# A change to a kernel

A Trainium2 kernel in raw Bass. Each change is traced through the code before it is run; then its result is given, and at the end why.

## The inputs

From the reference program:

~~~python
D_MODEL = 1024
BATCH = 1
SEQ = 256
DEPTH = 1
MEM_LEN = 256
NORM_EPS = 1e-6
A_GROUPS = ((128, 1), (512, 4), (2048, 16))
A_N_GROUPS = len(A_GROUPS)
A_HEADS = 4
A_HEAD_DIM = 128
A_WIDTH = A_HEADS * A_HEAD_DIM
BLOCK = 128
R_HEAD = 64
R_HEADS = 8
R_WIDTH = R_HEADS * R_HEAD
R_DECAY_LORA = 64
R_AAA_LORA = 64
R_GATE_LORA = 128
R_GN_EPS = 64e-5
C_HEADS = 4
C_HEAD_DIM = 128
C_WIDTH = C_HEADS * C_HEAD_DIM
ROPE_THETA = 500000.0
ROT_DIM = A_HEAD_DIM // 4
N_BRANCH = 3
BRANCH_WIDTH = 512
N_EXPERTS = 32
TOP_K = 4
D_FF = D_MODEL
SWIGLU_ALPHA = 1.702
SWIGLU_LIMIT = 7.0
MOE_ROWS = 256
A_QKV_COLS = A_N_GROUPS * A_WIDTH
R_COLS = 3 * R_WIDTH + R_DECAY_LORA + R_AAA_LORA + R_GATE_LORA
R_SPLITS = (R_WIDTH, 2 * R_WIDTH, 3 * R_WIDTH, 3 * R_WIDTH + R_DECAY_LORA,
            3 * R_WIDTH + R_DECAY_LORA + R_AAA_LORA)
GATE_COLS = N_BRANCH * D_MODEL
OFF_AQ = 0
OFF_AK = OFF_AQ + A_QKV_COLS
OFF_AV = OFF_AK + A_QKV_COLS
OFF_R = OFF_AV + A_QKV_COLS
~~~

The reference program's inputs, by name, type and shape:

~~~text
x: float32 [1, 256, 1024]
mem: float32 [1, 256, 1024]
positions: int32 [1, 256]
norm_mix: float32 [1, 1024]
w_in: float32 [1, 1024, 9984]
b_gate: float32 [1, 3072]
a_q_gain: float32 [1, 128]
a_k_gain: float32 [1, 128]
r_mu: float32 [1, 1792]
r_w0: float32 [1, 512]
r_w2: float32 [1, 64, 512]
r_a0: float32 [1, 512]
r_a2: float32 [1, 64, 512]
r_g2: float32 [1, 128, 512]
r_k_k: float32 [1, 512]
r_k_a: float32 [1, 512]
r_r_k: float32 [1, 8, 64]
r_ln_w: float32 [1, 512]
r_ln_b: float32 [1, 512]
mem_norm: float32 [1, 1024]
w_mem_kv: float32 [1, 1024, 1024]
c_q_gain: float32 [1, 128]
c_k_gain: float32 [1, 128]
w_branch: float32 [1, 3, 512, 1024]
w_out: float32 [1, 1024, 1024]
norm_ffn: float32 [1, 1024]
router_w: float32 [1, 1024, 32]
router_b: float32 [1, 32]
exp_w1: float32 [1, 32, 1024, 2048]
exp_b1: float32 [1, 32, 2048]
exp_w2: float32 [1, 32, 1024, 1024]
exp_b2: float32 [1, 32, 1024]
~~~

## The kernel

This version passes the check below. Parts that the changes do not touch are left out, as marked.

~~~python
import math
from contextlib import ExitStack
import concourse.bass as bass
from concourse import mybir
# ... lines 5 to 10 stand in the diff
P = 128
D = 1024
T = 256
NT = T // P
KC = D // P
W = 512
HEADS, HD = 4, 128
# ... lines 18 to 41 left out
OFF_CQ = OFF_R + R_COLS
OFF_GATE = OFF_CQ + W
# ... lines 44 to 53 left out
ORDER = [("vec", 0), ("normx", 0), ("rz", 0), ("angle", 0), ("rz", 1), ("rz", 2), ("rz", 3), ("normm", 0), ("kk_raw", 0), ("lora", 0),
# ... lines 55 to 58 left out
         ("av", 1), ("seq", 0), ("attn_s", 1), ("seq", 1), ("attn_t", 1), ("seq", 2), ("aq", 2), ("seq", 3), ("ak", 2),
         ("gn", 0), ("av", 2), ("gn2", 0), ("attn_s", 2), ("gates", (1, 0)), ("gates", (1, 1)), ("attn_t", 2),
         ("gates", (1, 2)), ("gates", (1, 3)), ("outA", 0), ("gates", (0, 0)), ("gates", (0, 1)), ("gates", (0, 2)),
# ... lines 62 to 77 stand in the diff
TURNS = GROUP * PIECES // SLOTS
QUADS = E // GROUP
def build(nc, A, out):
    ctx = ExitStack()
    with ctx:
        def sb(name, shape, dt=F32):
            return ctx.enter_context(nc.sbuf_tensor(name, shape, dt))
        sems = {}
        def S(name):
# ... lines 87 to 97 stand in the diff
        merged = sb("merged", [P, KC, T])
        EA = sb("EA", [P, 8, 1024])
        vecT = sb("vecT", [P, NROWS])
# ... lines 101 to 130 left out
            return rows[r0:r0 + n, :]
        def row_source(name):
# ... lines 133 to 139 stand in the diff
            return ap.rearrange("p (m t) -> p m t", t=CH)
        r_, k_, v_, bv = FA[:, 0, :], FA[:, 1, :], FA[:, 2, :], FA[:, 4, :]
        wag = FA[:, 3, 0:2 * T].rearrange("p (a t) -> p a t", t=T)
# ... lines 143 to 152 left out
        zq, zk = A1[:, 0, :].rearrange("p (t n) -> p t n", t=NT), A1[:, 1, :].rearrange("p (t n) -> p t n", t=NT)
        qT, kT = ch(A1[:, 2, :]), ch(A1[:, 3, :])
        vv, O = A1[:, 4, :].rearrange("p (t n) -> p t n", t=NT), A1[:, 5, :].rearrange("p (t n) -> p t n", t=NT)
# ... lines 156 to 171 stand in the diff
        def piece_no(g, j, s):
# ... lines 173 to 179 stand in the diff
        def products(eng, g, j, s):
            reached(eng, f"slot_used{piece_slot(j, s)}", piece_no(g, j, s) + 1)
        family = {"mT": "hT", "nT": "hT", "kt": "vt", "bt": "vt", "lak": "lab", "lrb": "lab", "lrk": "lab", "lw": "lora",
                  "la": "lora", "lg": "lora", "ck": "qk", "cq": "qk", "aq": "qk", "ak": "qk", "av": "cv", "ckT": "qkT",
                  "cqT": "qkT", "aqT": "qkT", "akT": "qkT", "bn": "gn", "gm": "gn", "gv": "gn"}
        ledger, by_kind, in_bank = {}, {}, []
        def Filled(kind):
            return S(f"{family.get(kind, kind)}_filled")
        def Drained(kind):
            return S(f"{family.get(kind, kind)}_drained")
        def filled(eng, kind, *idx):
            b, n = ledger[(kind, idx)]
            eng.wait_ge(Filled(kind), n)
            return banks[b]
        def drained(eng, kind, *idx):
            eng.wait_ge(Drained(kind), ledger[(kind, idx)][1])
# ... lines 196 to 198 left out
        def prob(g, t):
            if g < NG:
                nk = 128 * (t + 1)
# ... lines 202 to 207 left out
        def reached(eng, name, value):
            if not isinstance(value, int) or value > 0:
                eng.wait_ge(S(name), value)
# ... lines 211 to 224 left out
        xgT = EA[:, 3, 512:1024].rearrange("p (k c) -> p k c", c=CAP)
        glu, sig = EA[:, 4, 0:W], EA[:, 4, W:2 * W]
# ... lines 227 to 233 stand in the diff
        block = ctx.enter_context(nc.Block())
        @block.tensor
        def _(pe):
            mm = nc.tensor.matmul
            def claim(kind, *idx):
                b = len(in_bank) % 8
                if len(in_bank) >= 8:
                    drained(pe, in_bank[-8][0], *in_bank[-8][1])
                f = family.get(kind, kind)
                by_kind[f] = by_kind.get(f, 0) + 1
                ledger[(kind, idx)] = (b, by_kind[f])
                in_bank.append((kind, idx))
                return banks[b]
            def done(ins, kind):
                ins.then_inc(Filled(kind), 1)
            def vec(_):
                pe.wait_ge(S("ident_landed"), 16)
                pe.wait_ge(S("rows_landed"), 16 * len(ROWS))
                done(nc.tensor.transpose(claim("vec")[:, 0:NROWS], rows[0:NROWS, :], ident[0:NROWS, 0:NROWS]), "vec")
            def turn(kind, src, sem):
# ... lines 254 to 256 left out
            def turn_tile(kind, src, t):
                for half in range(2):
                    bank = claim(kind, t, half)
                    for j in range(4):
# ... lines 261 to 282 stand in the diff
                drained(pe, "rz", 13)
                for p in range(PAIRS):
                    for kind, lhs, rhs in (("lw", w2a[0:64, p * P:(p + 1) * P], wag[0:64, 0, :]),
# ... lines 286 to 297 stand in the diff
                        pe.wait_ge(S("rot_done"), srckind[1] * NT + t + 1)
                    else:
                        drained(pe, srckind[1], t)
                    bank = claim(kind, t)
                    for h in range(HEADS):
                        ins = nc.tensor.transpose(bank[:, h * P:(h + 1) * P], src[:, t, h * P:(h + 1) * P], ident)
                    done(ins, kind)
            def ck(_):
# ... lines 306 to 322 stand in the diff
            def kkn(_):
                pe.wait_ge(S("const_landed"), 16)
# ... lines 325 to 338 left out
            def tok(_):
# ... lines 340 to 347 left out
            def L(_):
# ... lines 349 to 368 left out
            def inv_b(l):
# ... lines 370 to 380 left out
            def seq(c):
# ... lines 382 to 423 left out
            def gn(_):
                for c in range(NCH):
                    drained(pe, "sY", c)
                for half in range(2):
                    done(mm(claim("gm", half)[:, :], cc("jblk"), yB[:, half * W:(half + 1) * W], start=True, stop=True), "gm")
            def gn2(_):
                pe.wait_ge(S("gnsq_ready"), 1)
# ... lines 431 to 443 stand in the diff
                        for t in range(NT):
                            pe.wait_ge(S("rot_done"), (g * 2 + i) * NT + t + 1)
                            bank = claim(kind, g, t)
# ... lines 447 to 462 left out
            def attn_t(g):
                for t, part, h0, nh, nk, k0 in tile_parts(g):
                    pr_, _ = prob(g, t)
                    pe.wait_ge(S("probs_ready"), NT * ORDER_ATTN.index(g) + t + 1)
# ... lines 467 to 473 left out
                for t in range(NT):
                    _, pt = prob(g, t)
                    parts = [p for p in tile_parts(g) if p[0] == t]
                    for p in parts:
                        drained(pe, "pT", g, t, p[1])
                    if g < NG:
                        for tt in range(NT):
                            drained(pe, "av", g, tt)
                    else:
                        for tt in range(NT):
                            drained(pe, "cv", tt)
# ... lines 485 to 493 left out
            def out_heads(n):
                for t in range(NT):
                    pe.wait_ge(S("o_ready"), NT * (n - 1) + t + 1)
                    bank = claim("oT", n, t)
                    for h in range(HEADS):
                        ins = nc.tensor.transpose(bank[:, h * P:(h + 1) * P], O[:, t, h * P:(h + 1) * P], ident)
# ... lines 500 to 510 stand in the diff
                        else:
# ... lines 512 to 523 stand in the diff
                                     start=(kc == 0), stop=(kc == KC - 1))
                        done(ins, "wo")
                        if t:
                            (turn_x, logits)[half](t - 1)
            def turn_x(t):
                for half in range(2):
                    drained(pe, "wo", t, half)
# ... lines 531 to 635 left out
        def _(dve):
# ... lines 637 to 640 left out
                ins.then_inc(S("dve_step"), 1)
                dve.wait_ge(S("dve_step"), steps[0])
# ... lines 643 to 648 stand in the diff
                drained(dve, "vec")
                link(ts(omm[:, :], vcol("r_mu", 0, 14), -1.0, 1.0, ALU.mult, ALU.add))
# ... lines 651 to 678 left out
            def scaled(name, src, dst, sem, i):
                dve.wait_ge(S("rstd_ready"), NORMS.index(name) + 1)
                for t in range(NT):
                    ts(dst[:, t, :], src[:, t, :], rst[:, i + t:i + t + 1], None, ALU.mult).then_inc(S(sem), 1)
            def turned(kind, gain, dst):
                for t in range(NT):
                    turned_tile(kind, gain, dst, t)
            def turned_tile(kind, gain, dst, t):
                for half in range(2):
                    ps = filled(dve, kind, t, half)
                    drain(tt(dst[:, 4 * half:4 * half + 4, t * P:(t + 1) * P],
                             ps[:, :].rearrange("p (a b) -> p a b", b=P),
# ... lines 691 to 704 stand in the diff
                    drain(stt(d, ps[:, 0:T - 1], vcol("r_mu", n), d, ALU.mult, ALU.add), "rz")
            def kk_raw(_):
                drained(dve, "rz", 13)
# ... lines 708 to 750 left out
            def ck(_):
# ... lines 752 to 754 left out
            def cq(_):
# ... lines 756 to 763 left out
            def attn_s(g):
                m_new, m_old = mx[:, g % 2, :, :], mx[:, (g + 1) % 2, :, :]
                n_at = ORDER_ATTN.index(g)
                for t in range(NT):
                    pr_, _ = prob(g, t)
                    parts = [p for p in tile_parts(g) if p[0] == t]
                    for _t, part, h0, nh, nk, k0 in parts:
# ... lines 771 to 777 left out
                        drained(dve, "sc", g, t, part)
# ... lines 779 to 785 left out
            def attn_t(g):
                n_at = ORDER_ATTN.index(g)
                for t in range(NT):
                    ps = filled(dve, "pv", g, t)
                    dve.wait_ge(S("probs_ready"), NT * n_at + t + 1)
                    if g in (0, NG):
                        if g == 0 and t == 0:
                            for tt_ in range(NT):
                                dve.wait_ge(S("oT_filled"), ledger[("oT", (1, tt_))][1])
# ... lines 795 to 806 left out
                        tt(o3, o3, each(mx[:, 3, t, :], HD), ALU.mult).then_inc(S("o_ready"), 1)
# ... lines 808 to 813 stand in the diff
                        tt(merged[:, c, :], ps[:, 0:T], sg[c % 2], ALU.mult).then_inc(S("pj_drained"), 1)
                    else:
                        tt(gp[c % 2], ps[:, 0:T], sg[c % 2], ALU.mult).then_inc(S("pj_drained"), 1)
                        dve.wait_ge(S("pj_drained"), ledger[("pj", (b, c))][1])
                        tt(merged[:, c, :], merged[:, c, :], gp[c % 2], ALU.add).then_inc(S("merged_ready"), 1)
            def L(_):
                for kind, dst, mask in (("lab", LabT, "strict"), ("lak", LakT, "strict"), ("lrb", LrbT, "incl"), ("lrk", LrkT, "incl")):
                    for half in range(2):
                        ps = filled(dve, kind, half)
                        s = slice(half * W, (half + 1) * W)
                        drain(tt(mm64(dst[:, s]), mm64(ps[:, :]), rep(cc(mask), 8), ALU.mult), kind)
# ... lines 825 to 833 left out
            def inv_b(l):
# ... lines 835 to 841 left out
            def seq(c):
# ... lines 843 to 863 left out
            def gn2(_):
# ... lines 865 to 875 left out
                dve.wait_ge(S("pj_filled"), ledger[("pj", (2, KC - 1))][1])
                tt(yT[:, :, :].rearrange("p a b -> p (a b)"), gnd, g_, ALU.mult).then_inc(S("yb_ready"), 1)
            def wo(_):
                for t in range(NT):
                    for half in range(2):
                        ps = filled(dve, "wo", t, half)
                        s = slice(half * W, (half + 1) * W)
                        drain(tt(x[:, t, s], x[:, t, s], ps[:, :], ALU.add), "wo")
# ... lines 884 to 887 left out
            def choose(t):
                dve.wait_ge(S("late_landed"), 16 * 5)
                dve.wait_ge(S("zero_ready"), 1)
                dve.wait_ge(S("rstd_ready"), NORMS.index(("ffn", t)) + 1)
# ... lines 892 to 905 left out
            stages = {"vec": vec, "normx": normx, "angle": angle, "normm": normm, "kk_raw": kk_raw, "rz": rz, "kk": kkn, "bonus": bonus, "tilde": tilde,
                      "ck": ck, "cq": cq, "attn_s": attn_s, "attn_t": attn_t, "gates": gates, "L": L, "inv_a": inv,
# ... lines 908 to 913 stand in the diff
                for t in range(NT):
# ... lines 915 to 917 left out
            for t in range(NT):
                dve.wait_ge(S("rstd_ready"), NORMS.index(("ffn", t)) + 1)
                drained(dve, "wo", t, 1)
                ts(xn[:, t, :], x[:, t, :], rst[:, 4 + t:5 + t], None, ALU.mult).then_inc(S("xn_ready"), 1)
# ... lines 922 to 1010 left out
        def _(act):
            a = nc.scalar
            def drain(ins, kind):
# ... lines 1014 to 1019 stand in the diff
            act.dma_start(posi[:, :], A["positions"].rearrange("o (t p) -> p (o t)", p=P), allow_slow_non_contiguous=True).then_inc(S("pos_landed"), 16)
            def squares(name, i, n, src, junk, wait=True):
                if NORMS.index(name):
                    act.wait_ge(S("squares_ready"), NORMS.index(name))
# ... lines 1024 to 1026 left out
            def vec(_):
                pass
            def normx(_):
                act.wait_ge(S("x_landed"), 16)
                squares("x", 0, NT, lambda t: x[:, t, :], lambda t: A1[:, 3 + t, :])
                act.dma_start(const[:, P:NCONST], A["consts"][:, P:NCONST]).then_inc(S("const_landed"), 16)
                for i, name in enumerate(("a_q_gain", "a_k_gain", "c_q_gain", "c_k_gain")):
                    act.dma_start(gains[:, i, :], A[name].to_broadcast([P, HD])).then_inc(S("gains_landed"), 16)
# ... lines 1035 to 1040 stand in the diff
                act.wait_ge(S("angle_ready"), 1)
                rs = A1[:, 5, 128:128 + NT * HALF].rearrange("p (t k) -> p t k", t=NT)
                rc = A1[:, 5, 192:192 + NT * HALF].rearrange("p (t k) -> p t k", t=NT)
# ... lines 1044 to 1046 left out
                a.activation(trig[:, :, ROT + HALF:2 * ROT], rs, ACT.Sin).then_inc(S("trig_ready"), 1)
            dst_rz = [ch(r_), ch(k_), ch(v_), wag]
# ... lines 1049 to 1056 stand in the diff
                drained(act, "rz", 13)
                a.activation(wag[0:64, 0, :], wag[0:64, 0, :], ACT.Tanh).then_inc(S("wlo_ready"), 1)
                a.activation(wag[:, 1, :], wag[:, 1, :], ACT.Sigmoid).then_inc(S("wlo_ready"), 1)
                for p in range(PAIRS):
                    ps = filled(act, "lw", p)
                    drain(a.activation(ch(sgw)[:, p, :], ps[:, 0:T], ACT.Sigmoid, bias=vcol("r_w0", p)), "lw")
                    ps = filled(act, "la", p)
                    drain(a.activation(ch(a_)[:, p, :], ps[:, 0:T], ACT.Sigmoid, bias=vcol("r_a0", p)), "la")
                    ps = filled(act, "lg", p)
                    drain(copy(ch(g_)[:, p, :], ps[:, 0:T]), "lg")
# ... lines 1067 to 1069 left out
            def ck(_):
# ... lines 1071 to 1076 left out
            def cv(_):
                for t in range(NT):
                    ps = filled(act, "cv", t)
                    drain(copy(vv[:, t, :], ps[:, :]), "cv")
            def evac_T(kind, idx, dst):
                t = idx[-1]
                ps = filled(act, kind, *idx)
                drain(copy(dst[:, :, t * P:(t + 1) * P], ps[:, :].rearrange("p (h k) -> p h k", k=P)), kind)
            def cq(_):
# ... lines 1086 to 1099 left out
            def attn_s(g):
# ... lines 1101 to 1114 left out
            def attn_t(g):
                for t, part, h0, nh, nk, k0 in tile_parts(g):
                    _, pt = prob(g, t)
                    ps = filled(act, "pT", g, t, part)
                    drain(copy(pt[:, h0:h0 + nh, :, :].rearrange("p h b k -> p (h b k)"), ps[:, 0:nh * nk]), "pT")
                if g == NG:
                    outs(1)
            def outs(n):
                for t in range(NT):
                    ps = filled(act, "oT", n, t)
                    if n == 2:
                        act.wait_ge(S("pj_filled"), ledger[("pj", (1, KC - 1))][1])
                    drain(copy(yT[:, :, t * P:(t + 1) * P], ps[:, :].rearrange("p (h k) -> p h k", k=P)), "oT")
            def gates(part):
# ... lines 1129 to 1134 stand in the diff
                    drain(a.activation(sg[c % 2], ps[:, 0:T], ACT.Sigmoid, bias=vcol("b_gate", 8 * b + c)), "gz")
            def tok(_):
                for kind, dst in (("vt", Vt), ("kt", Kt), ("bt", Bt)):
                    for half in range(2):
                        ps = filled(act, kind, half)
                        drain(copy(dst[:, half * W:(half + 1) * W], ps[:, :]), kind)
# ... lines 1141 to 1144 left out
            def av(g):
                for t in range(NT):
                    ps = filled(act, "av", g, t)
                    drain(copy(vv[:, t, :], ps[:, :]), "av")
            def inv(l):
                if l:
                    for half in range(2):
                        ps = filled(act, "iT", l, half)
                        drain(copy(Tm[:, half * W:(half + 1) * W], ps[:, :]), "iT")
            def gn2(_):
                drained(act, "gv", 1)
                a.activation(gnr, gnr, ACT.Sqrt).then_inc(S("gn_root"), 1)
            stages = {"vec": vec, "normx": normx, "angle": angle, "rz": rz, "lora": lora, "kk": kkn, "ck": ck, "cv": cv, "cq": cq,
# ... lines 1158 to 1163 stand in the diff
                for half in range(2):
                    drained(act, "wo", t, half)
# ... lines 1166 to 1169 left out
            def expert(g, j, n):
                k = GROUP * g + j
                for i, bank in enumerate((U0, U1)):
                    products(act, g, j, 2 * i + 1)
                    reached(act, "tu_filled", 2 * k)
                    copy(usb[:, i * W:(i + 1) * W], bank[:, :]).then_inc(S("u_evac"), 1)
# ... lines 1176 to 1179 left out
                copy(GTw, GB[:, 0:T]).then_inc(S("gt_evac"), 1)
                products(act, g, j, 5)
                copy(ysb, YB[:, :]).then_inc(S("y_evac"), 1)
            def serve(r):
                if isinstance(r, int):
                    act.wait_ge(S("gate_turned"), 1)
                    copy(GTw, GB[:, 0:T]).then_inc(S("gt_evac"), 1)
# ... lines 1187 to 1198 left out
        def _(pool):
# ... lines 1200 to 1210 left out
            def normx(_):
# ... lines 1212 to 1214 left out
            def ck(_):
                for t in range(NT):
                    root(8 + 4 * t, HEADS, HD)
            def cq(_):
# ... lines 1219 to 1265 left out
            def inv(l):
# ... lines 1267 to 1270 left out
                else:
                    pool.wait_ge(S("iT_filled"), ledger[("iT", (l, 1))][1])
# ... lines 1273 to 1287 left out
        def _(sp):
            sp.dma_start(x[:, :, :], A["x"].rearrange("o (t p) n -> p (o t) n", p=P)).then_inc(S("x_landed"), 16)
# ... lines 1290 to 1306 stand in the diff
                w2 = A["exp_w2"][0, bass.ds(e, 1), :, :].rearrange("o (k p) n -> p (o k) n", p=P)
# ... lines 1308 to 1327 stand in the diff
            sp.dma_start(b1raw.rearrange("p (q f) -> p q f", f=P),
# ... lines 1329 to 1339 stand in the diff
            def load_groups(r, first):
                with sp.Fori(first, QUADS) as g:
# ... lines 1342 to 1344 left out
            sp.wait_ge(S("flag_ready"), 1)
# ... lines 1346 to 1349 left out
            sp.wait_ge(S("all_added"), 1)
            sp.dma_start(out.rearrange("o (t p) n -> p (o t) n", p=P), x[:, :, :]).then_inc(S("out_written"), 16)
# ... lines 1352 to 1370 stand in the diff
    def put(name, val):
        a, n = CONST[name]
# ... lines 1373 to 1410 left out
~~~

## The check

Each version is built for the chip and then run in the instruction-level simulator with its race detector on. The run must end, and the outputs must be finite and agree with the reference within bounds. A version can fail by a data race, a semaphore race, a deadlock, NaN or inf, wrong values, a read of memory that it has not written, or a refusal by the build. The simulator fills memory that was never written with NaN and refuses most reads of bytes that still belong to an earlier tile. The race detector takes semaphore waits and drains, with what follows from them, as order. Queue order serves between TensorE's matmuls and transposes, except in the row-tile case below; on another engine it does not order a compute instruction's write after an earlier compute instruction's read, whatever the distance. It also counts as data races, when nothing orders them, two engines on one PSUM bank and 32-partition quadrant, reads included; two matmuls from different row tiles of one tiling mode into one bank and quadrant; and two Pool instructions in which different Q7 cores both read or both write the same 16 partitions, the cores being counted from each operand's start partition. A wait on an engine's compute instruction covers its earlier compute instructions. Most reads of SBUF or PSUM bytes last written under another tensor's name are refused, padding included.

## Change 1, to the kernel above

~~~diff
--- before.py
+++ after.py
@@ -5,6 +5,7 @@
 from concourse.alu_op_type import AluOpType as ALU
 import numpy as np
 F32 = mybir.dt.float32
+F32R = mybir.dt.float32r
 I32 = mybir.dt.int32
 ACT = mybir.ActivationFunctionType
 AX = mybir.AxisListType.X
@@ -62,16 +63,35 @@
          ("gates", (0, 3)), ("wo", 0)]
 NORMS = ["x", "mem"] + [("ck", t) for t in range(NT)] + [("cq", t) for t in range(NT)] + \
     [(k, g, t) for g in range(NG) for k in "qk" for t in range(NT)] + [("ffn", t) for t in range(NT)]
+def quarters(stage, arg):
+    return {"rz": 4 if arg != 3 else 2, "cq": 4, "aq": 4, "ak": 4, "av": 4, "gates": 2}.get(stage, 0)
 def weight_loads():
-    out = [("r", i) for i in range(4)] + [("mk", 0), ("mv", 0), ("cq", 0)]
+    lasts = {"ck": 5, "cv": 5, "gates": 3.3, "L": 4.5, "tok": 3, "attn_s": 3, "attn_t": 3, "inv_a": 1, "inv_b": 2, "seq": 2}
+    out, free, now, q = {}, [0.0] * RAW, 0.0, 0
     for st, a in ORDER:
-        if st in ("aq", "ak", "av"):
-            out += [(st, a)]
+        names = {"rz": [("r", a, h) for h in range(2 if a != 3 else 1)], "ck": [("mk", 0, 0), ("mk", 0, 1)],
+                 "cv": [("mv", 0, 0), ("mv", 0, 1)]}.get(st, [])
+        if st in ("cq", "aq", "ak", "av"):
+            names = [(st, a, 0), (st, a, 1)]
         if st == "gates":
-            b, part = a
-            out += {0: [("g0", b), ("wb", b)], 2: [("g1", b)]}.get(part, [])
-    return out + [("wo", 0), ("wo", 1)]
-RING = 4
+            names = [("g", a[0], a[1])] + ([("wb", a[0], a[1] // 2)] if a[1] % 2 == 0 else [])
+        takes = lasts.get(st, quarters(st, a))
+        for n, name in enumerate(names):
+            slot = free.index(min(free))
+            if name[0] in PLAIN:
+                out[name] = (None, slot)
+                free[slot] = now + takes * (2 if st == "gates" else 1)
+            else:
+                out[name] = (q, slot)
+                free[slot] = now + 2 * n - 2
+                q += 2
+        now += takes
+    return out
+PLAIN = ("mk", "mv", "wb")
+RAW = 3
+QUARTERS = 4
+FIRST_QUARTER = {o: sum(quarters(*p) for p in ORDER[:i]) for i, o in enumerate(ORDER)}
+NQ = sum(quarters(*o) for o in ORDER)
 PIECES = 6
 SLOTS = 8
 GROUP = 4
@@ -87,11 +107,19 @@
             if name not in sems:
                 sems[name] = ctx.enter_context(nc.semaphore(name))
             return sems[name]
+        with ExitStack() as until_experts:
+            def part(name, shape):
+                return until_experts.enter_context(nc.sbuf_tensor(name, shape, F32R))
+            w_hi, w_lo = part("w_hi", [P, QUARTERS, 1024]), part("w_lo", [P, QUARTERS, 1024])
+            until_experts.enter_context(nc.sbuf_tensor("raw_slot_0", [P, 2048], F32))
+            h_lo = part("h_lo", [P, KC, T])
         ring = sb("ring", [P, PIECES, 4096])
+        with ExitStack() as until_experts:
+            h_hi = part("h_hi", [P, KC, T])
+        xn = sb("xn", [P, NT, D])
         const = sb("const", [P, NCONST])
         gains = sb("gains", [P, 4, HD])
         x = sb("x", [P, NT, D])
-        hT = sb("hT", [P, KC, T])
         A1 = sb("A1", [P, 6, 1024])
         PY = sb("PY", [P, 4096])
         PP, yT = PY[:, 0:3072], PY[:, 3072:4096].rearrange("p (h t) -> p h t", t=T)
@@ -133,7 +161,7 @@
             if name == "r_r_k":
                 return A[name].rearrange("o (a c) b -> (o a) (c b)", c=2)
             return A[name].rearrange("o (a b) -> (o a) b", b=P)
-        FA = ring[:, RING:PIECES, :].rearrange("p a (b c) -> p (a b) c", c=1024)
+        FA = ring[:, 4:PIECES, :].rearrange("p a (b c) -> p (a b) c", c=1024)
         def ch(ap):
             return ap.rearrange("p (a t) -> p a t", t=T)
         def mm64(ap):
@@ -156,16 +184,33 @@
         hx = PP[:, 0:2048].rearrange("p (t n) -> p t n", t=NT)
         memx = A1[:, 0:2, :]
         rows = A1[:, 2, 0:P]
-        memT = merged
+        memT, h32 = merged, merged
         sg = [A1[:, 0, 0:T], A1[:, 0, T:2 * T]]
         gp = [A1[:, 1, 0:T], A1[:, 1, T:2 * T]]
         loads = weight_loads()
-        load_no = {n: i for i, n in enumerate(loads)}
-        base = [sum(1 for i in range(len(loads)) if i % RING == s) if s < RING else 0 for s in range(SLOTS)]
-        def weights(eng, name):
-            i = load_no[name]
-            eng.wait_ge(S(f"slot_landed{i % RING}"), 16 * (i // RING + 1))
-            return ring[:, i % RING, :]
+        raw_slots = [ring[:, 2, 0:2048], ring[:, 3, 0:2048], ring[:, 3, 2048:4096]]
+        wo_slots = [A1[:, 2:6, :].rearrange("p a b -> p (a b)"), ring[:, 3, :]]
+        raw_no, in_slot = {}, [0] * RAW
+        for name, (q, slot) in loads.items():
+            in_slot[slot] += 1
+            raw_no[name] = in_slot[slot]
+        quarter_of = {q + i: (name, i) for name, (q, slot) in loads.items() if q is not None for i in range(2)}
+        def raw(eng, name):
+            slot = loads[name][1]
+            eng.wait_ge(S(f"raw_landed{slot}"), 16 * raw_no[name])
+            return raw_slots[slot]
+        def raw_quarter(eng, q):
+            name, i = quarter_of[q]
+            w = raw(eng, name)
+            if name[0] in ("r", "g"):
+                return w.rearrange("p (k n) -> p k n", n=256)[:, :, i * P:(i + 1) * P]
+            return w[:, i * 1024:(i + 1) * 1024].rearrange("p (k n) -> p k n", n=W)
+        def part_quarter(parts, q):
+            name, i = quarter_of[q]
+            return parts[:, q % QUARTERS, :].rearrange("p (k n) -> p k n", n=P if name[0] in ("r", "g") else W)
+        quarter_done = {}
+        def quarter_used(eng, q):
+            eng.wait_ge(*quarter_done[q])
         slots = [ring[:, s, :] for s in range(PIECES)] + [A1[:, 2:6, :].rearrange("p a b -> p (a b)"), PY[:, :]]
         def piece_slot(j, s):
             return (PIECES * j + s) % SLOTS
@@ -173,7 +218,7 @@
             return TURNS * g + (PIECES * j + s) // SLOTS
         def piece(eng, g, j, s):
             i = piece_slot(j, s)
-            eng.wait_ge(S(f"slot_landed{i}"), 16 * base[i] + 16 * piece_no(g, j, s) + 16)
+            eng.wait_ge(S(f"slot_landed{i}"), 16 * piece_no(g, j, s) + 16)
             return slots[i]
         def piece_used(ins, j, s):
             ins.then_inc(S(f"slot_used{piece_slot(j, s)}"), 1)
@@ -227,7 +272,6 @@
         lin, actT = EA[:, 5, 0:W], EA[:, 5, W:2 * W]
         ysb = EA[:, 6, 0:W]
         usb = A1[:, 0, :]
-        xn = hT[:, :, :].rearrange("p a b -> p (a b)").rearrange("p (t n) -> p t n", t=NT)
         hnT = A1[:, 0:2, :].rearrange("p a (b t) -> p (a b) t", t=T)
         XG, U0, U1, TU, YB, C0, C1, GB = banks
         LO, HI = slice(0, CAP), slice(CAP, 2 * CAP)
@@ -261,22 +305,42 @@
                         c = 4 * half + j
                         ins = nc.tensor.transpose(bank[:, j * P:(j + 1) * P], src[:, t, c * P:(c + 1) * P], ident)
                     done(ins, kind)
-            def channel_chunk(bank, w, c, rhs, nk=KC, width=W):
-                for kc in range(nk):
-                    ins = mm(bank[:, 0:T], w[:, kc * width + c * P:kc * width + (c + 1) * P], rhs[:, kc, :],
-                             start=(kc == 0), stop=(kc == nk - 1))
-                return ins
+            def channel_quarter(kind, idx, q):
+                bank = claim(kind, *idx)
+                pe.wait_ge(S("w_lo_ready"), q + 1)
+                hi, lo = part_quarter(w_hi, q), part_quarter(w_lo, q)
+                for kc in range(KC):
+                    mm(bank[:, 0:T], hi[:, kc, :], h_hi[:, kc, :], start=(kc == 0), stop=False)
+                    mm(bank[:, 0:T], hi[:, kc, :], h_lo[:, kc, :], start=False, stop=False)
+                    ins = mm(bank[:, 0:T], lo[:, kc, :], h_hi[:, kc, :], start=False, stop=(kc == KC - 1))
+                done(ins, kind)
+                quarter_done[q] = (Filled(kind), ledger[(kind, tuple(idx))][1])
+            def token_quarters(kind, idx, q0):
+                tiles = [claim(kind, *idx, t) for t in range(NT)]
+                for q in range(q0, q0 + 4):
+                    pe.wait_ge(S("w_lo_ready"), q + 1)
+                    hi, lo = part_quarter(w_hi, q), part_quarter(w_lo, q)
+                    for t, bank in enumerate(tiles):
+                        for k in range(2):
+                            kc, ts_ = 2 * (q - q0) + k, slice(t * P, (t + 1) * P)
+                            mm(bank[:, :], h_hi[:, kc, ts_], hi[:, k, :], start=(kc == 0), stop=False)
+                            mm(bank[:, :], h_hi[:, kc, ts_], lo[:, k, :], start=False, stop=False)
+                            ins = mm(bank[:, :], h_lo[:, kc, ts_], hi[:, k, :], start=False, stop=(kc == KC - 1))
+                        if q == q0 + 3:
+                            done(ins, kind)
+                    if q < q0 + 3:
+                        quarters_used[0] += 1
+                        ins.then_inc(S("quarter_used"), 1)
+                        quarter_done[q] = (S("quarter_used"), quarters_used[0])
+                    else:
+                        quarter_done[q] = (Filled(kind), ledger[(kind, (*idx, NT - 1))][1])
+            quarters_used = [0]
             def rz(i):
                 if i == 0:
-                    for t in range(NT):
-                        for half in range(2):
-                            drained(pe, "hT", t, half)
-                w = weights(pe, ("r", i))
-                width = W if i < 3 else 256
-                for c in range(width // P):
-                    bank = claim("rz", 4 * i + c)
-                    ins = channel_chunk(bank, w, c, hT, width=width)
-                    done(ins, "rz")
+                    pe.wait_ge(S("h_lo_ready"), 4)
+                q = FIRST_QUARTER[("rz", i)]
+                for c in range(quarters("rz", i)):
+                    channel_quarter("rz", (4 * i + c,), q + c)
             def lora(_):
                 pe.wait_ge(S("lora_landed"), 48)
                 pe.wait_ge(S("wlo_ready"), 2)
@@ -286,12 +350,17 @@
                                            ("la", w2a[64:128, p * P:(p + 1) * P], wag[64:128, 0, :]),
                                            ("lg", g2w[:, p * P:(p + 1) * P], wag[:, 1, :])):
                         done(mm(claim(kind, p)[:, 0:T], lhs, rhs, start=True, stop=True), kind)
-            def token_tile(kind, t, src, w):
-                bank = claim(kind, t)
-                for kc in range(KC):
-                    ins = mm(bank[:, :], src[:, kc, t * P:(t + 1) * P], w[:, kc * W:(kc + 1) * W],
-                             start=(kc == 0), stop=(kc == KC - 1))
-                done(ins, kind)
+            def memory_tiles(kind, weight):
+                tiles = [claim(kind, t) for t in range(NT)]
+                for h in range(2):
+                    w = raw(pe, (weight, 0, h))
+                    for t, bank in enumerate(tiles):
+                        for k in range(4):
+                            kc = 4 * h + k
+                            ins = mm(bank[:, :], memT[:, kc, t * P:(t + 1) * P], w[:, k * W:(k + 1) * W],
+                                     start=(kc == 0), stop=(kc == KC - 1))
+                        if h:
+                            done(ins, kind)
             def heads_turn(kind, srckind, src):
                 for t in range(NT):
                     if srckind[0] == "A":
@@ -306,17 +375,11 @@
                 for t in range(NT):
                     for half in range(2):
                         drained(pe, "mT", t, half)
-                w = weights(pe, ("mk", 0))
-                for t in range(NT):
-                    token_tile("ck", t, memT, w)
+                memory_tiles("ck", "mk")
             def cv(_):
-                w = weights(pe, ("mv", 0))
-                for t in range(NT):
-                    token_tile("cv", t, memT, w)
+                memory_tiles("cv", "mv")
             def cq(_):
-                w = weights(pe, ("cq", 0))
-                for t in range(NT):
-                    token_tile("cq", t, hT, w)
+                token_quarters("cq", (), FIRST_QUARTER[("cq", 0)])
             def ckq_T(_):
                 heads_turn("ckT", ("C", "ck"), zk)
                 heads_turn("cqT", ("C", "cq"), zq)
@@ -431,13 +494,7 @@
                 for half in range(2):
                     done(mm(claim("gv", half)[:, :], cc("jblk"), gnq[:, half * W:(half + 1) * W], start=True, stop=True), "gv")
             def az(kind, g):
-                w = weights(pe, (kind, g))
-                for t in range(NT):
-                    bank = claim(kind, g, t)
-                    for kc in range(KC):
-                        ins = mm(bank[:, :], hT[:, kc, t * P:(t + 1) * P], w[:, kc * W:(kc + 1) * W],
-                                 start=(kc == 0), stop=(kc == KC - 1))
-                    done(ins, kind)
+                token_quarters(kind, (g,), FIRST_QUARTER[(kind, g)])
             def attn_s(g):
                 if g < NG:
                     for i, (kind, src) in enumerate((("aqT", zq), ("akT", zk))):
@@ -500,11 +557,9 @@
                     done(ins, "oT")
             def gates(part):
                 b, i = part
-                wb = weights(pe, ("wb", b))
-                wg = weights(pe, (f"g{i // 2}", b))
                 for c in (2 * i, 2 * i + 1):
-                    bank = claim("gz", b, c)
-                    done(channel_chunk(bank, wg, c % 4, hT), "gz")
+                    channel_quarter("gz", (b, c), FIRST_QUARTER[("gates", part)] + c - 2 * i)
+                    wb = raw(pe, ("wb", b, i // 2))
                     if c == 0:
                         if b == 1:
                             pe.wait_ge(S("yb_ready"), 1)
@@ -512,12 +567,16 @@
                             for t in range(NT):
                                 drained(pe, "oT", 1 if b == 2 else 2, t)
                     bank = claim("pj", b, c)
-                    done(channel_chunk(bank, wb, c, yT, nk=HEADS, width=D), "pj")
+                    for k in range(HEADS):
+                        ins = mm(bank[:, 0:T], wb[:, k * W + c % 4 * P:k * W + (c % 4 + 1) * P], yT[:, k, :],
+                                 start=(k == 0), stop=(k == HEADS - 1))
+                    done(ins, "pj")
             def wo(_):
                 pe.wait_ge(S("merged_ready"), (NG - 1) * KC)
                 for t in range(NT):
                     for half in range(2):
-                        w = weights(pe, ("wo", half))
+                        pe.wait_ge(S(f"wo_landed{half}"), 16)
+                        w = wo_slots[half]
                         bank = claim("wo", t, half)
                         for kc in range(KC):
                             ins = mm(bank[:, :], merged[:, kc, t * P:(t + 1) * P], w[:, kc * W:(kc + 1) * W],
@@ -643,6 +702,14 @@
             def drain(ins, kind):
                 ins.then_inc(Drained(kind), 1)
             tt, ts, stt = v.tensor_tensor, v.tensor_scalar, v.scalar_tensor_tensor
+            split = [0]
+            def low_parts(n):
+                while split[0] < min(n, NQ):
+                    q = split[0]
+                    dve.wait_ge(S("w_hi_ready"), q + 1)
+                    tt(part_quarter(w_lo, q), raw_quarter(dve, q), part_quarter(w_hi, q).bitcast(F32),
+                       ALU.subtract).then_inc(S("w_lo_ready"), 1)
+                    split[0] += 1
             def vec(_):
                 ps = filled(dve, "vec")
                 drain(v.tensor_copy(vecT[:, :], ps[:, 0:NROWS]), "vec")
@@ -691,14 +758,21 @@
                              each(vcol(gain, 4 * half, 4), P), ALU.mult), kind)
             def normx(_):
                 scaled("x", x, hx, "h_ready", 0)
-                turned("hT", "norm_mix", hT)
+                turned("hT", "norm_mix", h32)
+                for i in range(4):
+                    t, half = i // 2, i % 2
+                    s = (slice(None), slice(4 * half, 4 * half + 4), slice(t * P, (t + 1) * P))
+                    dve.wait_ge(S("h_hi_ready"), i + 1)
+                    drained(dve, "hT", t, half)
+                    tt(h_lo[s], h32[s], h_hi[s].bitcast(F32), ALU.subtract).then_inc(S("h_lo_ready"), 1)
             def normm(_):
                 scaled("mem", memx, memx, "memn_ready", 2)
                 turned("mT", "mem_norm", memT)
             dst_rz = [ch(r_), ch(k_), ch(v_), wag]
             def rz(i):
-                for c in range(4 if i < 3 else 2):
+                for c in range(quarters("rz", i)):
                     n = 4 * i + c
+                    low_parts(n + QUARTERS)
                     ps = filled(dve, "rz", n)
                     dve.wait_ge(S("rz_scaled"), n + 1)
                     d = dst_rz[i][:, c, 1:T]
@@ -808,6 +882,7 @@
             def gates(part):
                 b, i = part
                 for c in (2 * i, 2 * i + 1):
+                    low_parts(FIRST_QUARTER[("gates", part)] + c - 2 * i + QUARTERS)
                     ps = filled(dve, "pj", b, c)
                     drained(dve, "gz", b, c)
                     if ORDER_GATES.index(b) == 0:
@@ -908,6 +983,9 @@
                       "inv_b": inv_b, "aq": lambda g: az("aq", g), "ak": lambda g: az("ak", g),
                       "seq": seq, "gn": gn, "gn2": gn2, "wo": wo}
             for st, arg in ORDER:
+                n = quarters(st, arg)
+                if st not in ("vec", "normx"):
+                    low_parts(FIRST_QUARTER[(st, arg)] + (n if st in ("cq", "aq", "ak", "av") else 1 if n else 0) + QUARTERS - 1)
                 if st in stages:
                     stages[st](arg)
             def one_hot(e):
@@ -1014,6 +1092,15 @@
                 ins.then_inc(Drained(kind), 1)
             def copy(o, i):
                 return a.activation(o, i, ACT.Copy)
+            split = [0]
+            def high_parts(n):
+                while split[0] < min(n, NQ):
+                    q = split[0]
+                    src = raw_quarter(act, q)
+                    if q >= QUARTERS:
+                        quarter_used(act, q - QUARTERS)
+                    copy(part_quarter(w_hi, q), src).then_inc(S("w_hi_ready"), 1)
+                    split[0] += 1
             act.dma_start(ident, A["consts"][:, 0:P]).then_inc(S("ident_landed"), 16)
             for name in list(ROWS)[0::2]:
                 act.dma_start(row_tile(name), row_source(name)).then_inc(S("rows_landed"), 16)
@@ -1035,6 +1122,11 @@
                 act.dma_start(w2a[0:64, :], A["r_w2"][0]).then_inc(S("lora_landed"), 16)
                 act.dma_start(w2a[64:128, :], A["r_a2"][0]).then_inc(S("lora_landed"), 16)
                 act.dma_start(g2w, A["r_g2"][0]).then_inc(S("lora_landed"), 16)
+                for i in range(4):
+                    t, half = i // 2, i % 2
+                    s = (slice(None), slice(4 * half, 4 * half + 4), slice(t * P, (t + 1) * P))
+                    drained(act, "hT", t, half)
+                    copy(h_hi[s], h32[s]).then_inc(S("h_hi_ready"), 1)
             def angle(_):
                 act.wait_ge(S("mem_landed"), 16)
                 squares("mem", 2, NT, lambda t: memx[:, t, :], lambda t: A1[:, 3 + t, :])
@@ -1049,8 +1141,9 @@
             def rz(i):
                 if i == 0:
                     act.wait_ge(S("omm_ready"), 1)
-                for c in range(4 if i < 3 else 2):
+                for c in range(quarters("rz", i)):
                     n = 4 * i + c
+                    high_parts(n + QUARTERS)
                     ps = filled(act, "rz", n)
                     a.activation(dst_rz[i][:, c, :], ps[:, 0:T], ACT.Copy, scale=omm[:, n:n + 1]).then_inc(S("rz_scaled"), 1)
             def lora(_):
@@ -1129,6 +1222,7 @@
                 b, i = part
                 n0 = ORDER_GATES.index(b) * KC
                 for c in (2 * i, 2 * i + 1):
+                    high_parts(FIRST_QUARTER[("gates", part)] + c - 2 * i + QUARTERS)
                     ps = filled(act, "gz", b, c)
                     if c >= 2 or n0:
                         act.wait_ge(S("pj_drained"), n0 + c - 1)
@@ -1158,6 +1252,9 @@
                       "ckq_T": ckq_T, "tilde": tilde, "attn_s": attn_s, "attn_t": attn_t, "outA": lambda _: outs(2), "gates": gates,
                       "tok": tok, "av": av, "inv_a": inv, "aq": lambda g: az("aq", g), "ak": lambda g: az("ak", g), "gn2": gn2}
             for st, arg in ORDER:
+                n = quarters(st, arg)
+                if st not in ("vec", "normx"):
+                    high_parts(FIRST_QUARTER[(st, arg)] + (n if st in ("cq", "aq", "ak", "av") else 1 if n else 0) + QUARTERS - 1)
                 if st in stages:
                     stages[st](arg)
             for t in range(NT):
@@ -1290,17 +1387,17 @@
             for name in list(ROWS)[1::2]:
                 sp.dma_start(row_tile(name), row_source(name)).then_inc(S("rows_landed"), 16)
             w_in, w_b, w_o, w_kv = A["w_in"][0], A["w_branch"][0], A["w_out"][0], A["w_mem_kv"][0]
-            def source(kind, i):
+            def source(kind, i, h):
                 cols = {"r": OFF_R + W * i, "cq": OFF_CQ, "aq": W * i, "ak": A_COLS + W * i, "av": 2 * A_COLS + W * i,
-                        "g0": OFF_GATE + D * i, "g1": OFF_GATE + D * i + W}
+                        "g": OFF_GATE + D * i}
+                if kind in ("r", "g"):
+                    return w_in[:, cols[kind] + 256 * h:cols[kind] + 256 * (h + 1)]
+                rows_ = slice(512 * h, 512 * (h + 1))
                 if kind in cols:
-                    c = cols[kind]
-                    return w_in[:, c:c + (256 if (kind, i) == ("r", 3) else W)]
+                    return w_in[rows_, cols[kind]:cols[kind] + W]
                 if kind == "wb":
-                    return w_b[i]
-                if kind == "wo":
-                    return w_o[:, W * i:W * (i + 1)]
-                return w_kv[:, 0:W] if kind == "mk" else w_kv[:, W:2 * W]
+                    return w_b[i][:, W * h:W * (h + 1)]
+                return w_kv[rows_, 0:W] if kind == "mk" else w_kv[rows_, W:2 * W]
             def load_piece(e, g, j, s):
                 i = piece_slot(j, s)
                 w1 = A["exp_w1"][0, bass.ds(e, 1), :, :].rearrange("o (k p) n -> p (o k) n", p=P)
@@ -1308,20 +1405,37 @@
                 reached(sp, f"slot_used{i}", piece_no(g, j, s))
                 src, n = (w1[:, :, s * W:(s + 1) * W], W) if s < 4 else (w2[:, 4 * (s - 4):4 * (s - 3), :], D)
                 sp.dma_start(slots[i].rearrange("p (k n) -> p k n", n=n), src).then_inc(S(f"slot_landed{i}"), 16)
-            last_use = last_filled
-            for n, (kind, i) in enumerate(loads):
-                if n >= RING:
-                    k2, idx = last_use(loads[n - RING])
-                    filled(sp, k2, *idx)
+            def load_wo(half):
+                if half == 0:
+                    drained(sp, "oT", 2, NT - 1)
+                else:
+                    for slot in (1, 2):
+                        last = occupant[slot]
+                        if loads[last][0] is not None:
+                            sp.wait_ge(S("w_lo_ready"), loads[last][0] + 2)
+                        else:
+                            filled(sp, "pj", last[1], 4 * last[2] + 3)
+                sp.dma_start(wo_slots[half].rearrange("p (k n) -> p k n", n=W),
+                             w_o[:, W * half:W * (half + 1)].rearrange("(k p) n -> p k n", p=P)).then_inc(S(f"wo_landed{half}"), 16)
+            occupant = {}
+            for n, (name, (q, slot)) in enumerate(loads.items()):
+                if slot in occupant:
+                    old = occupant[slot]
+                    if loads[old][0] is not None:
+                        sp.wait_ge(S("w_lo_ready"), loads[old][0] + 2)
+                    elif old[0] == "wb":
+                        filled(sp, "pj", old[1], 4 * old[2] + 3)
+                    else:
+                        filled(sp, {"mk": "ck", "mv": "cv"}[old[0]], NT - 1)
+                occupant[slot] = name
+                if n == 3:
+                    sp.dma_start(memx, A["mem"].rearrange("o (t p) n -> p (o t) n", p=P)).then_inc(S("mem_landed"), 16)
                 if n == len(loads) - 1:
-                    drained(sp, "oT", 2, NT - 1)
-                    load_piece(1, 0, 1, 0)
-                if n == 2:
-                    sp.dma_start(memx, A["mem"].rearrange("o (t p) n -> p (o t) n", p=P)).then_inc(S("mem_landed"), 16)
-                src = source(kind, i)
-                rows_, cols_ = src.shape
-                dst = ring[:, n % RING, 0:rows_ // P * cols_].rearrange("p (k n) -> p k n", n=cols_)
-                sp.dma_start(dst, src.rearrange("(k p) n -> p k n", p=P)).then_inc(S(f"slot_landed{n % RING}"), 16)
+                    load_wo(0)
+                src = source(*name)
+                dst = raw_slots[slot].rearrange("p (k n) -> p k n", n=src.shape[1])
+                sp.dma_start(dst, src.rearrange("(k p) n -> p k n", p=P)).then_inc(S(f"raw_landed{slot}"), 16)
+            load_wo(1)
             sp.wait_ge(S("zero_ready"), 1)
             for half, s in enumerate((0, CAP)):
                 sp.dma_start(ysb[s:s + E, :], A["exp_b2"][0, :, half * W:(half + 1) * W]).then_inc(S("late_landed"), 16)
@@ -1329,11 +1443,11 @@
                          A["exp_b1"][0].rearrange("e (c f) -> (e c) f", f=P).rearrange("(q p) f -> p q f", p=P)).then_inc(S("late_landed"), 16)
             sp.dma_start(rw, A["router_w"][0].rearrange("(k p) e -> p k e", p=P)).then_inc(S("late_landed"), 16)
             sp.dma_start(rbias, A["router_b"].to_broadcast([P, E])).then_inc(S("late_landed"), 16)
+            filled(sp, "gz", 0, KC - 1)
             filled(sp, "pj", 0, KC - 1)
-            for m in (7, 0, 3, 4, 5, 1, 2):
-                if m < RING:
-                    k2, idx = last_use(loads[[i for i in range(len(loads)) if i % RING == m][-1]])
-                    filled(sp, k2, *idx)
+            for m in (0, 1, 2, 4, 5, 7, 3, 6):
+                if m == 3:
+                    filled(sp, "wo", NT - 1, 1)
                 load_piece(m // PIECES, 0, m // PIECES, m % PIECES)
             for m in range(SLOTS, GROUP * PIECES):
                 load_piece(m // PIECES, 0, m // PIECES, m % PIECES)
@@ -1352,19 +1466,6 @@
             sp.wait_ge(S("out_written"), 16)
 ORDER_ATTN = [a for s, a in ORDER if s == "attn_s"]
 ORDER_GATES = [a[0] for s, a in ORDER if s == "gates" and a[1] == 0]
-def last_filled(load):
-    kind, i = load
-    if kind == "r":
-        return "rz", ((3, 7, 11, 13)[i],)
-    if kind in ("mk", "mv", "cq"):
-        return {"mk": "ck", "mv": "cv", "cq": "cq"}[kind], (NT - 1,)
-    if kind in ("aq", "ak", "av"):
-        return kind, (i, NT - 1)
-    if kind == "wo":
-        return "wo", (NT - 1, i)
-    if kind == "wb":
-        return "pj", (i, KC - 1)
-    return "gz", (i, 3 if kind == "g0" else 7)
 def shape_constants():
     p = np.arange(P)[:, None]
     c = np.zeros((P, NCONST), np.float32)
~~~

### Trace

1. Hunks in order.
- F32R is added.
- `weight_loads` becomes a plan {name: (quarter, slot)} in ORDER order over three raw slots. `quarters`, `FIRST_QUARTER` and `NQ` are new.
- `w_hi`, `w_lo`, a placeholder and `h_lo` lie under `ring`; `h_hi` lies under `xn`; hT goes.
- FA keeps ring slots 4 and 5. h32 and memT both name `merged`.
- New helpers are `raw`, `raw_quarter`, `part_quarter` and `quarter_used`. `base` leaves the landed counts.
- PE gains `channel_quarter`, `token_quarters`, `memory_tiles` and split gates; wo reads `wo_slots`.
- DVE gains `low_parts` and h_lo; ACT gains `high_parts` and h_hi.
- SP gains half-size sources, slot waits, `load_wo` and a new order of first expert pieces.

2. Space and aliasing. Per partition, w_hi is 4·1024·4 = 16384 bytes, w_lo 16384, the placeholder 8192 and h_lo 8·256·4 = 8192, so 49152 in all. The stack closes and `ring` (98304) starts at the same base. So w_hi = ring slot 0, w_lo = slot 1, placeholder = first half of slot 2, h_lo = its second half. `raw_slots` are ring[2, 0:2048] and both halves of ring[3], which miss all three. h_hi (8192) coincides with xn (8192), and xn replaces the removed hT, so the total does not grow. `part` looks up `until_experts` at call time, so the second `with` gets its own stack.

3. Are bytes read under their own name? w_hi, w_lo, h_hi and h_lo are written and read under those names; `.bitcast(F32)` keeps the tensor. Raw data is written by SP through `ring` and read through `ring`. Ring slots 0, 1 and 2 are rewritten by DMA before expert reads. xn is written by `ts(xn[:, t, :], ...)` after the wo drain. No foreign-name read appears.

4. Quarter shapes. ("r",0,h): 1024 rows by 256 columns gives 8·256 = 2048 elements; quarter i is [:, :, 128i:128i+128], 1024 elements, matching n=P. ("aq",g,h): 512 rows by 512 gives 4·512; quarter i covers two row blocks. `kc = 2 * (q - q0) + k` runs 0..7. ("g",b,i) starts at D·b + 256·i, so c = 2i and 2i+1 match. ("wb",b,h) takes columns 512h, and `c % 4 * P` indexes them. r 3 has one load and two quarters. The quarter counters agree with FIRST_QUARTER.

5. Arithmetic. hi·hi + hi·lo + lo·hi is kept; first start is `kc == 0`, later ones false, stop at kc 7. In `token_quarters` the two tiles are in separate claimed banks, so one start does not clear the other. The operands are ones that ACT and DVE wrote as F32R, and outputs stay in one bank. Only lo·lo is lost.

6. Is `merged` overwritten early? h32 is read by ACT (`copy(h_hi[s], h32[s])`) and by DVE's subtraction; normm then writes memT in the same bytes on DVE. ACT's reads are covered by DVE's `h_hi_ready` waits. DVE's own reads need more than queue order. PE waits `h_lo_ready` 4 in rz(0), and DVE waits rz_filled before normm. That chain closes it.

7. Reuse of w_hi and w_lo. For q=4, ACT waits for rz_filled of quarter 0; PE had waited for `w_lo_ready` 1, which also covers DVE's read of w_hi. DVE's write of w_lo 4 waits for `w_hi_ready` 5 and inherits the same. For token stages, quarters 0 to 2 use `quarter_used` and the last uses Filled of the last tile. All reads are covered.

8. Raw slots. The plan gives r00 and r01 slot 0, r10 slot 0, r11 slot 1, r20 slot 2, r21 slot 0, r30 slot 1. r01 waits for `w_lo_ready` 2, and r10 for 4. ACT's `high_parts(4)` before rz(0) needs r01; DVE's `low_parts(4)` supplies the release. The mem load goes out before r11 and after r10, which depends only on quarters 0 to 3, so ACT's `mem_landed` wait is met. Two DMAs never share a slot's semaphore in flight, because each reload waits for a consumer that saw the earlier landing.

9. Can prefetch lock? rz(2) at c=3 calls `high_parts(15)`, so ACT wants quarter 14, the first of cq. At time 14 free is [8, 10, 6]: mk0 takes slot 2 and mk1 slot 0, both held until ck. If cq follows ck directly in the load order, cq0 and cq1 take slot 1 and wait only for w_lo 14 and 16. That runs. ORDER lines 55 to 58, which hold these stages, are left out. NORMS puts ck before cq but says nothing of cv. The hazard remains conditional.

10. Gates. wb(b,0) holds one slot until pj(b,3), and until then g loads pass through the other two. wb(b,1) gets the third slot at gates 2 and g(b,3) reuses the slot of g(b,2) or that of wb(b,0). At c=3 ACT wants the first quarter of g(b,3); even a wait on pj(b,3) needs only PE and earlier drains. The later printed stages do not lock. Where gates for b=2 stand is left out.

11. wo. `load_wo(0)` comes before ("g",0,3) and waits for oT 2. Before outA, ACT asks only for `high_parts(NQ-5)`, so it never needs that last load. A1[:, 2:6] is free after the oT drain: sg and gp are rows 0 and 1. `load_wo(1)` waits for the last occupants of slots 1 and 2.

12. Expert pieces. gz(0,7) covers slots 0 and 1, h_lo and quarter use; pj(0,7) covers wb and PY. Pieces 3 and 6 wait for wo(1,1), the last PE read of both wo slots. Landed counts start at zero now on every slot, in line with `16 * piece_no + 16`. xn over h_hi is safe because the wo drain follows every gz matmul.

13. Weighing. No race, stale name, shape or range fault shows in printed lines. The riskiest new access is the memT write over h32, closed by `pe.wait_ge(S("h_lo_ready"), 4)` and the rz fills. The chief doubt is the three-slot plan around ck, cv and cq, where an unseen order could give a deadlock. The printed lines do not establish that order, so the forecast is a pass with a real share for deadlock.

Verdict before the run: it passes the check (chance of passing: 63 in 100).

### Result

The version deadlocked.

~~~text
DeadlockException: Deadlock detected!
simulate(): machine quiescent with 17 timeline(s) still parked — deadlock:
  core 0 I-436: parked on SemWait { wait: SyncWait { sync_type: semaphore, id: 111, ant_name: Some("memn_ready"), wait_mode: sem_ge_imm, wait_value: Some(1), wait_reg: None }, receive_overhead_ns: 12 }
  core 0 I-5435: parked on SemWait { wait: SyncWait { sync_type: semaphore, id: 222, ant_name: Some("w_hi_ready"), wait_mode: sem_ge_imm, wait_value: Some(15), wait_reg: None }, receive_overhead_ns: 11 }
  core 0 I-7646: parked on SemWait { wait: SyncWait { sync_type: semaphore, id: 119, ant_name: Some("raw_landed2"), wait_mode: sem_ge_imm, wait_value: Some(48), wait_reg: None }, receive_overhead_ns: 4 }
  core 0 I-8623: parked on SemWait { wait: SyncWait { sync_type: semaphore, id: 226, ant_name: Some("kk_raw"), wait_mode: sem_ge_imm, wait_value: Some(1), wait_reg: None }, receive_overhead_ns: 35 }
[cut]
~~~

## Trying a fix

Step 9 found it: ACT wants quarter 14, hence `w_hi_ready` 15 for DVE. `raw_landed2` 48 is slot 2's third load, likely ("cq",0,0) behind mk0; `memn_ready` shows normm unreached. The message is cut. Capping lookahead until cq breaks the cycle and keeps the slot plan.

~~~diff
--- before.py
+++ after.py
@@ -93,4 +93,6 @@
 FIRST_QUARTER = {o: sum(quarters(*p) for p in ORDER[:i]) for i, o in enumerate(ORDER)}
 NQ = sum(quarters(*o) for o in ORDER)
+def ahead(o, n):
+    return min(n, FIRST_QUARTER[("cq", 0)]) if ORDER.index(o) < ORDER.index(("cq", 0)) else n
 PIECES = 6
 SLOTS = 8
@@ -773,5 +775,5 @@
                 for c in range(quarters("rz", i)):
                     n = 4 * i + c
-                    low_parts(n + QUARTERS)
+                    low_parts(ahead(("rz", i), n + QUARTERS))
                     ps = filled(dve, "rz", n)
                     dve.wait_ge(S("rz_scaled"), n + 1)
@@ -986,5 +988,5 @@
                 n = quarters(st, arg)
                 if st not in ("vec", "normx"):
-                    low_parts(FIRST_QUARTER[(st, arg)] + (n if st in ("cq", "aq", "ak", "av") else 1 if n else 0) + QUARTERS - 1)
+                    low_parts(ahead((st, arg), FIRST_QUARTER[(st, arg)] + (n if st in ("cq", "aq", "ak", "av") else 1 if n else 0) + QUARTERS - 1))
                 if st in stages:
                     stages[st](arg)
@@ -1144,5 +1146,5 @@
                 for c in range(quarters("rz", i)):
                     n = 4 * i + c
-                    high_parts(n + QUARTERS)
+                    high_parts(ahead(("rz", i), n + QUARTERS))
                     ps = filled(act, "rz", n)
                     a.activation(dst_rz[i][:, c, :], ps[:, 0:T], ACT.Copy, scale=omm[:, n:n + 1]).then_inc(S("rz_scaled"), 1)
@@ -1255,5 +1257,5 @@
                 n = quarters(st, arg)
                 if st not in ("vec", "normx"):
-                    high_parts(FIRST_QUARTER[(st, arg)] + (n if st in ("cq", "aq", "ak", "av") else 1 if n else 0) + QUARTERS - 1)
+                    high_parts(ahead((st, arg), FIRST_QUARTER[(st, arg)] + (n if st in ("cq", "aq", "ak", "av") else 1 if n else 0) + QUARTERS - 1))
                 if st in stages:
                     stages[st](arg)
~~~

ACT and DVE now stop at 14 quarters until cq, so normm and ck need nothing from a slot that ck itself must release. At cq, both ck and cv are behind ACT, and the cq loads can land. No count or buffer changes. The remaining risk lies in the left-out stages, in a later lookahead past a held wb load, and in races that the early deadlock hid; the printed gates order looks free of a cycle. Chance of passing: 77 in 100.

The patched version passed the check.

The pass bears out the capped lookahead as a cure for this cycle; the patched version was not run on a chip. The place of ck and cv before cq rests on left-out lines. The pass fits it, and so does the wait on `raw_landed2` 48: with cq straight after ck, that wait would be on `raw_landed1` 48. The patch gives up splitting quarters 14 to 16 before cq and keeps every later prefetch. Lookahead past a held wb load in `gates` has no such guard, and the run shows no fault there. The `rz` hunks and the stage-entry hunks were not tested apart.

## Why change 1 failed

The rule comes from the code: an engine issues in program order, so a prefetch may not wait for a load whose slot is freed only after work that stands behind this prefetch. Before the change `weights(pe, ...)` made PE wait for a weight load in the stage that used it, with no conversion by ACT or DVE ahead of it. On a chip (not run) the same semaphore waits could never be met, so it would hang.

The trace in hindsight. Step 9 found the cycle, then left it open: "The hazard remains conditional." It treated the position of cv as unknown. The removed line `out = [("r", i) for i in range(4)] + [("mk", 0), ("mv", 0), ("cq", 0)]` printed the kernel's own load order, mv before cq. That is strong evidence, though not proof of the stage order. With the plan worked through in that order, cq's first half gets slot 2 and stands behind mv's second half, which waits for ck.

Step 13 then weighed the cycle below a pass. Step 10's "do not lock" was not fully established, since the slots on entry to the gates depend on unseen stages. The patched version leaves those loads as they were, and its pass shows no lock there. The slot assignments in step 8 and the counts in step 11 hold. The trace named no second fault, and the run showed none.

To carry over. When a change adds prefetch inside an in-order stage, run the load plan by hand to the furthest load asked for, and check that neither that load nor an earlier one in its queue waits for a stage that cannot release the slot until the prefetching engine has moved on. A wait on a later stage that other engines can complete alone does no harm. Use removed lines as evidence for an order that is not printed.
